# A change to a kernel

A Trainium2 kernel in Tile. Each change is traced through the code before it is run; then its result is given, and at the end why.

## The inputs

From the reference program:

~~~python
D_MODEL = 1024
BATCH = 1
SEQ = 256
DEPTH = 1
N_HEADS_A = 8
HEAD_DIM = 64
WIDTH_A = N_HEADS_A * HEAD_DIM
IDX_HEADS = 8
IDX_DIM = 64
TOPK_MAX = 256
N_HEADS_B = 8
WIDTH_B = N_HEADS_B * HEAD_DIM
N_BUCKETS = 32
MAX_DISTANCE = 128
PEER_HEADS = 8
N_KEYS = 128
N_EXPERTS = N_KEYS * N_KEYS
PEER_QDIM = 256
PEER_HALF = PEER_QDIM // 2
PEER_TOPK = 16
Q_BLOCK = 128
TOK_CHUNK = 128
EPS = 1e-6
IN_SPLIT_SIZES = (WIDTH_A, WIDTH_A, WIDTH_A,
                  IDX_HEADS * IDX_DIM, IDX_DIM, IDX_HEADS,
                  WIDTH_B, WIDTH_B, WIDTH_B,
                  D_MODEL, D_MODEL)
IN_WIDTH = 3 * WIDTH_A + IDX_HEADS * IDX_DIM + IDX_DIM + IDX_HEADS + 3 * WIDTH_B + 2 * D_MODEL
MEM_LEN = 256
CONV_CH = D_MODEL // 4
MOBA_WIDTH = D_MODEL // 2
N_MOBA_HEADS = MOBA_WIDTH // HEAD_DIM
GLA_WIDTH = D_MODEL // 4
N_GLA_HEADS = 4
GLA_DV = GLA_WIDTH // N_GLA_HEADS
GLA_DK = GLA_DV // 2
GLA_KEY_WIDTH = N_GLA_HEADS * GLA_DK
GLA_GATE_RANK = 16
GLA_CHUNK = 64
def setup_inputs(seed=0):
    out = dict(first_inputs(seed))
    for name, value in second_inputs(seed + 1).items():
        if name != "x":
            out[name + "_2"] = value
    return out
def setup_inputs(seed=0):
    import zlib
    import numpy as np
    out = dict(_drawn_inputs(seed))
    spreads = {}
    factors = {'b_ada': 3.869,
     'norm1_g': 3.13,
     'norm2_g': 2.907,
     'sc_conv_b_2': 6.102,
     'gla_b_gate_2': 8.0,
     'gla_norm_g_2': 4.015,
     'norm_xattn_g_2': 8.0,
     'norm_mem_g_2': 7.302,
     'ffn_conv_b_2': 23.552,
     'norm_ffn_g_2': 8.0}
    for name, (base, spread) in spreads.items():
        noise = np.random.default_rng([zlib.crc32(name.encode()), seed]).standard_normal(out[name].shape)
        drawn = base * np.exp(spread * noise) if base else spread * noise
        out[name] = __import__('jax').numpy.asarray(drawn.astype(out[name].dtype))
    for name, factor in factors.items():
        out[name] = (out[name] * factor).astype(out[name].dtype)
    return out
~~~

## The kernel

This version passes the check below. Parts that the changes do not touch are left out, as marked.

~~~python
import math
from contextlib import ExitStack
import numpy as np
import concourse.bass as bass
import concourse.tile as tile
from concourse import mybir
FT = mybir.dt.float32
FR = mybir.dt.float32r
BF = mybir.dt.bfloat16
U32 = mybir.dt.uint32
AF = mybir.ActivationFunctionType
OP = mybir.AluOpType
AX = mybir.AxisListType
PSUM = bass.MemoryType.PSUM
DRAM = bass.MemoryType.DRAM
T = 256
D = 1024
KT = 8
# ... lines 19 to 26 stand in the diff
ROUTE_PER = (1, 1, 2)
class Scratch:
    def __init__(self, flat):
        self.flat, self.at, self.names = flat, 0, {}
    def tile(self, shape, dtype, name=None, tag=None, bufs=1):
        key = (name, tuple(shape))
        views = self.names.setdefault(key, [])
        if len(views) < bufs:
            n = int(np.prod(shape[1:]))
            v = self.flat[:shape[0], self.at:self.at + n]
            self.at += n
            assert self.at <= self.flat.shape[1]
            if len(shape) == 3:
                v = v.rearrange("p (a b) -> p a b", b=shape[2])
            elif len(shape) == 4:
                v = v.rearrange("p (a b c) -> p a b c", b=shape[2], c=shape[3])
            views.append(v if dtype == FT else v.bitcast(dtype))
        else:
            views.append(views.pop(0))
        return views[-1]
class Turns:
    def __init__(self, scratch, turns):
        self.scratch, self.turns = scratch, turns
    def tile(self, shape, dtype, name=None, tag=None, bufs=None):
        return self.scratch.tile(shape, dtype, name="w_" + name, bufs=bufs or self.turns)
class Net:
    def __init__(self, ctx, tc, ap, dbg=None):
        self.ctx = ctx
        self.tc, self.nc, self.ap, self.dbg = tc, tc.nc, ap, dbg or (lambda *a: None)
        self.const = ctx.enter_context(tc.tile_pool(name="const", bufs=1))
        self.raw = ctx.enter_context(tc.tile_pool(name="raw", bufs=4))
        self.split_p = ctx.enter_context(tc.tile_pool(name="split", bufs=3))
        self.psp = ctx.enter_context(tc.tile_pool(name="ps", bufs=2, space=PSUM))
        self.hnp = ctx.enter_context(tc.tile_pool(name="hnp", bufs=1, side="right"))
        self.dram = ctx.enter_context(tc.tile_pool(name="dram", bufs=1, space=DRAM))
    def ps(self, shape, tag="mm"):
        return self.psp.tile(shape, FT, name="ps_" + tag, tag=tag, bufs={"acc": 4, "mm": 2, "sm": 2}[tag])
    def weights(self, src, eng="v", hl=None, behind=None):
        nc = self.nc
        raw = self.raw.tile([128, 1024], FT, name="wraw")
        nc.sync.dma_start(raw, src)
        h, l = hl or [self.split_p.tile([128, 1024], FR, name=n) for n in ("wh", "wl")]
        nc.scalar.activation(h, raw, AF.Copy)
        with self.tc.issue_after(behind.ins) if behind else ExitStack():
            (nc.vector if eng == "v" else nc.gpsimd).tensor_tensor(l, raw, h.bitcast(FT), op=OP.subtract)
        return h, l
    def hi_lo(self, name):
        return [self.hnp.tile([128, KT, T], FR, name=f"{name}{i}", tag=f"hn{i}") for i in range(2)]
    def split(self, h, l, src, chunk=512):
# ... lines 76 to 79 left out
        if len(src.shape) == 3:
            step = max(1, chunk // src.shape[2])
            for i in range(0, src.shape[1], step):
                s = slice(i, i + step)
                nc.scalar.activation(h[:, s], src[:, s], AF.Copy)
                nc.vector.tensor_tensor(l[:, s], src[:, s], h[:, s].bitcast(FT), op=OP.subtract)
        else:
            self.last_high = nc.scalar.activation(h, src, AF.Copy)
            nc.vector.tensor_tensor(l, src, h.bitcast(FT), op=OP.subtract)
    def split_scaled(self, h, l, src, g):
        nc = self.nc
        nc.scalar.activation(h, src, AF.Copy, scale=g)
        self.last_low = nc.vector.scalar_tensor_tensor(l, src, g, h.bitcast(FT), op0=OP.mult, op1=OP.subtract)
    def mm3(self, out, a, b, first, last, **kw):
        mm = self.nc.tensor.matmul
        mm(out, a[0], b[0], start=first, stop=False, **kw)
        mm(out, a[0], b[1], start=False, stop=False, **kw)
        self.last_mm = mm(out, a[1], b[0], start=False, stop=last, **kw)
    def fm_block(self, w, x, kts=KT, off=0, out=None):
        ps = self.ps([128, T]) if out is None else out
        for k in range(kts):
            o = off + k * 128
            self.mm3(ps, (w[0][:, o:o + 128], w[1][:, o:o + 128]), (x[0][:, k, :], x[1][:, k, :]),
                     k == 0, k == kts - 1)
        return ps
    def tm_block(self, src, x, ncol, engs, consume):
        per = 1024 // ncol
        ps = [self.ps([128, ncol], "acc") for _ in range(2)]
        for c in range(KT // per):
            w = self.weights(src[c], engs[c % 2])
            for i in range(per):
                k = c * per + i
                for tb in range(2):
                    t = slice(tb * 128, tb * 128 + 128)
                    self.mm3(ps[tb], (x[0][:, k, t], x[1][:, k, t]),
                             (w[0][:, i * ncol:(i + 1) * ncol], w[1][:, i * ncol:(i + 1) * ncol]),
                             k == 0, k == KT - 1)
        for tb in range(2):
            consume(tb, ps[tb])
# ... lines 119 to 141 left out
        ps = self.ps([128, 2], "sm")
        for tb in range(2):
# ... lines 144 to 156 left out
        ps = self.ps([128, 2, 128], "sm")
        for tb in range(2):
# ... lines 159 to 167 left out
    def constants(self):
# ... lines 169 to 173 left out
        self.ident = c.tile([128, 128], FT, name="ident")
        nc.vector.tensor_scalar(self.ident, diag, 0.0, None, op0=OP.is_equal)
# ... lines 176 to 180 left out
        self.vecs = c.tile([128, 7, 8], FT, name="vecs")
        self.b_ada = c.tile([128, 48], FT, name="b_ada")
        self.mod = c.tile([128, 48], FT, name="mod")
        self.gs = c.tile([128, 2, 8], FT, name="gs")
    def load_cond(self, pool):
        nc = self.nc
        row = pool.tile([1, D], FT, name="crow")
        nc.sync.dma_start(row, self.ap["c"])
        self.cond = pool.tile([128, D], FT, name="cond")
        for z in range(2):
            cs = slice(512 * z, 512 * z + 512)
            ps = self.ps([128, 512], "mm")
            nc.tensor.matmul(ps, self.ones[0:1, :], row[:, cs], start=True, stop=True)
            self.last_act = nc.scalar.activation(self.cond[:, cs], ps, AF.Silu)
        self.condd = self.dram.tile([1, D], FT, name="condd")
        nc.scalar.dma_start(self.condd, self.cond[0:1, :])
    def ada_one(self, pool, j, w=None):
        nc = self.nc
        if w is None:
            w = self.raw.tile([128, D], FT, name="wraw")
        nc.sync.dma_start(w, self.ap["w_ada"][j])
        junk = pool.tile([128, D], FT, name="junk")
        self.last_ada = nc.vector.scalar_tensor_tensor(junk, w, 1.0, self.cond, op0=OP.mult, op1=OP.mult,
                                                       accum_out=self.mod[:, j:j + 1])
    def ada_end(self, j0, j1):
        self.nc.vector.tensor_add(self.mod[:, j0:j1], self.mod[:, j0:j1], self.b_ada[:, j0:j1])
    def adaln(self, pool, y, r):
        nc = self.nc
        hl = self.hi_lo("hn2")
        for k in range(KT):
            z = pool.tile([128, T], FT, name="hn", tag="yt", bufs=2)
            nc.vector.tensor_mul(z, y[:, k], r)
            shift = self.mod[:, 24 + k:25 + k]
            nc.scalar.activation(hl[0][:, k], z, AF.Identity, bias=shift)
            nc.vector.scalar_tensor_tensor(hl[1][:, k], z, shift, hl[0][:, k].bitcast(FT), op0=OP.add, op1=OP.subtract)
        return hl
    def first_mixer(self):
        nc, tc, ap = self.nc, self.tc, self.ap
        with ExitStack() as es:
            x1 = es.enter_context(tc.tile_pool(name="x1", bufs=1, side="right"))
            x = self.x = x1.tile([128, KT, T], FT, name="x")
            P = es.enter_context(tc.tile_pool(name="m1", bufs=1))
            A = es.enter_context(tc.tile_pool(name="m1a", bufs=1))
            self.cm = P.tile([128, 256], FT, name="cm")
            nc.vector.tensor_scalar(self.cm, self.relx, 0.0, NEG, op0=OP.is_gt, op1=OP.mult)
# ... lines 226 to 229 left out
            self.load_cond(A)
            sq = P.tile([128, KT, T], FT, name="sqs", tag="bias1")
            for k in range(0, KT, 2):
# ... lines 233 to 235 left out
                    pair = nc.vector.tensor_add(sq[:, k - 2:k], sq[:, k - 2:k], sq[:, k:k + 2])
            nc.scalar.dma_start(self.vecs, self.ap["vecs"])
            nc.scalar.dma_start(self.b_ada, self.ap["b_ada"])
            self.table = self.exp_ln_table(self.last_act)
            ps = self.ps([128, T], "sm")
            for i, k in enumerate((0, 1, 4, 5)):
                nc.tensor.matmul(ps, self.ones, sq[:, k], start=i == 0, stop=i == 3)
# ... lines 243 to 338 stand in the diff
                nc.tensor.transpose(ps[:, tb], wiT[64:72, tb * 128:tb * 128 + 128], self.ident[64:72, 64:72])
            nc.vector.tensor_copy(wi, ps)
            with tc.issue_after(qi_last.ins):
                bk = P.tile([32, 384], FT, name="bk")
                nc.scalar.dma_start(bk, ap["bucket"])
                rb = P.tile([32, 8], FT, name="rb")
                nc.scalar.dma_start(rb, ap["rel_bias"])
                ps = self.ps([128, 384], "sm")
# ... lines 347 to 350 left out
                nc.scalar.dma_start(line, rr)
                rows = self.dram.tile([128, 8 * 384], FT, name="rows")[:, :]
                nc.scalar.dma_start(rows, bass.AP(tensor=line.tensor, offset=line.offset, ap=[[0, 128], [1, 8 * 384]]))
                bias = []
                for tb in range(2):
                    n = 128 * (tb + 1)
                    b = P.tile([128, 8, n], FT, name=f"bias{tb}")
# ... lines 358 to 368 stand in the diff
                    rv = rel[:, :nh * n].rearrange("p (a b) -> p a b", b=n)
                    nc.scalar.activation(rv, ps, AF.Relu)
                    for i in range(nh):
# ... lines 372 to 416 stand in the diff
            while todo:
                behind()
            self.ada_end(16, 40)
            mg = self.hi_lo("mg")
            for j2 in range(4):
                wa = self.weights(ap["w_proj"][2 * j2], "g")
                wb = self.weights(ap["w_proj"][2 * j2 + 1])
                for i in range(2):
                    j = 2 * j2 + i
                    pa = self.fm_block(wa, ya, 4, i * 512)
                    m = W.tile([128, T], FT, name="m")
                    nc.vector.tensor_mul(m, pa, sg[0][:, j])
                    pb = self.fm_block(wb, yb, 4, i * 512)
                    m2 = W.tile([128, T], FT, name="m2")
                    nc.vector.tensor_mul(m2, pb, sg[1][:, j])
# ... lines 432 to 434 left out
            gs = self.gs[:, 1]
            nc.vector.scalar_tensor_tensor(gs, self.mod[:, 32:40], 1.0, self.vecs[:, 1], op0=OP.add, op1=OP.mult)
            y2 = P.tile([128, KT, T], FT, name="y2", tag="sga")
            for j in range(8):
                ps = self.fm_block(self.weights(ap["w_out"][j]), mg)
                nc.vector.scalar_tensor_tensor(x[:, j], ps, self.mod[:, 16 + j:17 + j], x[:, j],
                                               op0=OP.mult, op1=OP.add)
                self.squares(P, tot, x, j)
                nc.vector.tensor_scalar(y2[:, j], x[:, j], gs[:, j:j + 1], None, op0=OP.mult)
            self.dbg("x_mix1", x)
            self.xd = self.dram.tile([128, KT, T], FT, name="xd")
            nc.scalar.dma_start(self.xd, x)
# ... lines 447 to 453 stand in the diff
            for i in range(per):
# ... lines 455 to 464 stand in the diff
        sts = [P.tile([128, 3, H], FT, name=f"st{tb}") for tb in range(2)]
        def group(tb, h0, ps):
            lg, st = lgs[tb], sts[tb]
            nh = ps.shape[1]
            hs = slice(h0, h0 + 2 * nh - 1, 2)
            src = logits(tb, lg, hs, ps)
            nc.vector.tensor_reduce(st[:, 0, hs], src, axis=AX.X, op=OP.max)
            nc.vector.tensor_scalar(st[:, 0, hs], st[:, 0, hs], -1.0 if scale is None else scale[:, 1, tb:tb + 1],
                                    None, op0=OP.mult)
            for i in range(nh):
                h = h0 + 2 * i
                nc.scalar.activation(lg[:, h], src[:, i], AF.Exp, bias=st[:, 0, h:h + 1],
                                     scale=1.0 if scale is None else scale[:, 0, tb:tb + 1],
                                     accum_out=st[:, 1, h:h + 1])
            nc.vector.reciprocal(st[:, 2, hs], st[:, 1, hs])
            for i in range(nh):
                h = h0 + 2 * i
                nc.vector.tensor_scalar(lg[:, h], lg[:, h], st[:, 2, h:h + 1], None, op0=OP.mult)
            if ready is None:
                todo.append((tb, hs))
            elif h0 % 2:
                todo.append((tb, slice(h0 - 1, h0 + 1)))
        for g in [slice(0, H // 2)] if ready is None else [slice(i, i + 1) for i in range(H // 2)]:
# ... lines 488 to 495 stand in the diff
            hl = range(H)[hs]
# ... lines 497 to 503 stand in the diff
                    nc.vector.tensor_copy(dst[sb][:, hs, o:o + 128], t[:, sb])
# ... lines 505 to 511 stand in the diff
        for hp in range(H // 2):
            ps = self.ps([128, T], "sm")
            for p in range(2):
                h = 2 * hp + p
# ... lines 516 to 524 stand in the diff
        for p in range(2):
            s = slice(64 * p, 64 * p + 64)
            z = self.ps([128, 384], "acc")
            nc.tensor.matmul(z[:, :256], kb[s, hp, :128], qb[s, hp], start=True, stop=True)
            self.last_mm = nc.tensor.matmul(z[:, 256:], kb[s, hp, 128:], qb[s, hp, 128:], start=True, stop=True)
            zs.append(z)
        yield
        az = W.tile([128, 2, 384], FT, name="az")
        lb = W.tile([128, 2, 384], FT, name="lb")
        l1 = W.tile([128, 2, 384], FT, name="l1")
        for p in range(2):
            nc.scalar.activation(az[:, p], zs[p], AF.Abs)
        nc.scalar.activation(az, az, AF.Exp, scale=-1.0)
        nc.scalar.activation(az, az, AF.Ln, bias=1.0)
        for p in range(2):
            nc.vector.scalar_tensor_tensor(lb[:, p], zs[p], 0.0, az[:, p], op0=OP.min, op1=OP.subtract)
# ... lines 541 to 543 left out
        up = self.upper[:, None, None, :].to_broadcast([128, 2, 2, 128])
        nc.vector.tensor_mul(diag(l1), diag(l1), up)
        yield
        pss = []
        for p in range(2):
            ps = self.ps([128, 384], "sm")
            nc.tensor.matmul(ps, self.lower, l1[:, p], start=True, stop=False, skip_group_check=True)
            self.last_mm = nc.tensor.matmul(ps[:, 128:256], self.ones, l1[:, p, 256:], start=False, stop=True,
                                            skip_group_check=True)
            pss.append(ps)
        yield
        for p in range(2):
            nc.vector.tensor_add(lb[:, p], lb[:, p], pss[p])
        self.last_stick = nc.scalar.activation(lb, lb, AF.Exp)
        nc.vector.tensor_mul(diag(lb), diag(lb), up)
        yield
        ps = self.ps([128, T], "sm")
        for p in range(2):
            s = slice(64 * p, 64 * p + 64)
            h = 2 * hp + p
            nc.tensor.matmul(ps[s], vb[:, 0, 64 * h:64 * h + 64], lb[:, p, :256], start=True, stop=False,
                             skip_group_check=True)
            self.last_mm = nc.tensor.matmul(ps[s, 128:], vb[:, 1, 64 * h:64 * h + 64], lb[:, p, 256:], start=False,
                                            stop=True, skip_group_check=True)
        yield
        self.split(yb[0][:, hp], yb[1][:, hp], ps)
    def peer(self):
        nc, tc, ap = self.nc, self.tc, self.ap
        hn = self.hn2
        P = self.ctx.enter_context(tc.tile_pool(name="p1", bufs=1))
        with ExitStack() as es:
            W = es.enter_context(tc.tile_pool(name="p1w", bufs=2))
            big = P.tile([128, 128, T], FT, name="big")
            flat = big.rearrange("p a b -> p (a b)")
            tail = Scratch(flat[:, 16384:])
# ... lines 579 to 583 left out
            ws = [self.weights(ap["peer_wq"][j], "g") for j in range(FIRST)]
            pss = [self.ps([128, T], "acc") for _ in range(FIRST)]
            for k in range(KT):
                o = slice(k * 128, k * 128 + 128)
                for ps, w in zip(pss, ws):
                    self.mm3(ps, (w[0][:, o], w[1][:, o]), (hn[0][:, k], hn[1][:, k]), k == 0, k == KT - 1)
            for j in range(16):
                ps = pss[j] if j < FIRST else self.fm_block(self.weights(ap["peer_wq"][j]), hn)
                nc.scalar.activation(q[:, j], ps, AF.Copy)
# ... lines 593 to 596 left out
            nc.gpsimd.tensor_copy(io4, io[:, :, None].to_broadcast([128, 128, 4]))
# ... lines 598 to 608 left out
            def topk(tb):
# ... lines 610 to 612 left out
                    ps = self.ps([128, 4, 128], "acc")
# ... lines 614 to 653 left out
            def gates(tb):
# ... lines 655 to 660 left out
                ps = self.ps([128, 3, 128], "sm")
                for c in range(3):
                    nc.tensor.transpose(ps[:, c], ie[:, c], self.ident)
                ts = slice(tb * 128, tb * 128 + 128)
# ... lines 665 to 695 left out
                    ps = self.ps([128, 4, 128], "sm")
# ... lines 697 to 719 left out
            acc = [self.ps([128, 2, T], "acc") for _ in range(4)]
# ... lines 721 to 725 left out
            def v_part(e, j, c, w):
                self.mm3(acc[j // 2][:, j % 2], (w[0][:, 128 * j:128 * j + 128], w[1][:, 128 * j:128 * j + 128]),
                         (c[:, 0], c[:, 1]), e == 0 and j % 2 == 0, e == 127, skip_group_check=True)
# ... lines 729 to 772 left out
    def second_mixer(self):
# ... lines 774 to 780 left out
        P = self.late
        W = Turns(P, 2)
        hl = self.h3
        wsrc = ap["w_in2"]
        nb = [0]
        ahead = []
# ... lines 787 to 790 left out
        def project(behind=None):
            w, i = load()
            ps = self.ps([128, T], ("mm", "acc", "acc")[i % 3])
            with tc.issue_after(behind.ins) if behind else ExitStack():
                return self.fm_block(w, hl, out=ps)
        for _ in range(4):
# ... lines 797 to 825 left out
        def blk(dst, rs):
            ps = ahead.pop(0) if ahead else project()
            nc.vector.tensor_mul(dst, ps[:dst.shape[0]], rs[:dst.shape[0]])
        def fm(name, n, rs):
            t = P.tile([128, n, T], FT, name=name)
            for j in range(n):
                blk(t[:, j], rs)
            return t
        def tm(name):
            t = P.tile([128, 2, 512], FT, name=name)
            self.tm_block(wsrc[nb[0]:nb[0] + 4], hl, 512, "gg",
                          lambda tb, ps: nc.scalar.activation(t[:, tb], ps, AF.Identity, scale=rc[:, tb:tb + 1]))
            nb[0] += 4
            return t
# ... lines 840 to 864 left out
        steps = self.probs(P, q, k, 8, True, [P.tile([128, 8, 128 * (tb + 1)], FT, name=f"mlg{tb}") for tb in range(2)],
# ... lines 866 to 875 left out
        for j in range(2):
# ... lines 877 to 887 left out
            pT = [next(steps) for _ in range(4 if j else 2)][-1]
# ... lines 889 to 901 left out
    def gla(self, P, W, y, lr, gq, gk):
        nc, ap = self.nc, self.ap
        L = Scratch(P.flat[:, :2 * D])
# ... lines 905 to 910 left out
        ps = self.ps([128, T], "sm")
        nc.tensor.matmul(ps, gw, lr, start=True, stop=True)
        az = P.tile([128, T], FT, name="gaz")
        b = P.tile([128, T], FT, name="gcum")
        nc.scalar.activation(az, ps, AF.Abs, bias=gb)
        nc.scalar.activation(az, az, AF.Exp, scale=-1.0)
        nc.scalar.activation(az, az, AF.Ln, bias=1.0)
        nc.vector.tensor_scalar(b, ps, gb, 0.0, op0=OP.add, op1=OP.min)
# ... lines 919 to 928 left out
        nc.scalar.activation(eb, b, AF.Exp, scale=i16)
        nc.scalar.activation(kd, b, AF.Exp, scale=-i16)
# ... lines 931 to 939 left out
        ps = self.ps([128, 2, 128], "sm")
        for tb in range(2):
# ... lines 942 to 947 left out
            ps = self.ps([128, T], "sm")
# ... lines 949 to 963 left out
        pas = [self.ps([128, 2, 64], "acc") for _ in range(4)]
# ... lines 965 to 974 left out
        po = self.ps([128, 2, 4, 64], "sm")
# ... lines 976 to 998 left out
        sg = L.tile([128, 2, 256], FT, name="gsg")
        nc.scalar.activation(sg, gvo[:, :, 256:], AF.Exp, scale=-1.0)
        nc.vector.tensor_scalar(sg, sg, 1.0, None, op0=OP.add)
# ... lines 1002 to 1007 left out
        ps = self.ps([128, 2, T], "sm")
# ... lines 1009 to 1036 left out
    def add_norm(self, x, j, ps, g, hl, tot, eng=None):
# ... lines 1038 to 1041 left out
    def xattn(self):
        nc, tc, ap = self.nc, self.tc, self.ap
        x = self.x
        P = Scratch(self.late.flat[:, 8208:16384])
        W = Turns(P, 2)
# ... lines 1047 to 1050 left out
        def ready(j):
# ... lines 1052 to 1058 left out
        *_, p = self.probs(P, q, self.mk, 4, False, [P.tile([128, 4, T], FT, name=f"xlg{tb}") for tb in range(2)],
# ... lines 1060 to 1067 left out
                ps = self.fm_block(w, y, 2, i * 256, self.ps([128, T], ("mm", "acc", "acc")[i % 3]))
                self.add_norm(x, 4 * c + i, ps, 6, *self.h5, eng=nc.gpsimd)
        self.dbg("x_xattn", x)
    def ffn(self):
# ... lines 1072 to 1074 left out
        P = Scratch(self.late.flat[:, 16384:])
        W = Turns(P, 3)
# ... lines 1077 to 1089 left out
        acc = [[self.ps([128, 512], "acc") for _ in range(2)] for _ in range(2)]
        def product(i, z, tag, behind=None):
            w = self.weights(ap["ffn_up"][2 * i + z], "vg"[z ^ (i < 2)], behind=behind)
            return self.fm_block(w, hl, out=self.ps([128, T], tag))
# ... lines 1094 to 1113 left out
        def transpose_x(tb):
            for j0 in range(0, 8, 4):
                ps = self.ps([128, 4, 128], "sm")
                for j in range(4):
                    nc.tensor.transpose(ps[:, j], x[:, j0 + j, tb * 128:tb * 128 + 128], self.ident)
                nc.scalar.activation(xt[:, tb, j0 * 128:j0 * 128 + 512], ps.rearrange("p a b -> p (a b)"), AF.Copy)
        early = [product(0, 0, "mm")]
        with tc.issue_after(self.last_mm.ins):
            sums = self.square_sum(tot)
        early.append(product(0, 1, "mm", self.last_low))
        r = self.spread(P, self.rstd(P, sums), "rstd")
        c = up(0, early)
        for i in range(1, NB - 1):
# ... lines 1127 to 1129 left out
            w = self.weights(ap["ffn_down"][i - 1])
# ... lines 1131 to 1136 left out
        two = [(i, c, self.weights(ap["ffn_down"][i], "g")) for i, c in two]
        xf = P.tile([128, 2, D], FT, name="xf")
        for tb in range(2):
            ss = W.tile([128, 4], FT, name="oss")
            for z in range(2):
                for i, c, w in two:
                    down(i, c, w, tb, z)
                cs = slice(512 * z, 512 * z + 512)
                nc.vector.tensor_add(xt[:, tb, cs], acc[tb][z], xt[:, tb, cs])
                jk = W.tile([128, 512], FT, name="ojk")
# ... lines 1147 to 1149 left out
            nc.vector.tensor_scalar(ss[:, 2:3], ss[:, 2:3], 1.0 / D, EPS, op0=OP.mult, op1=OP.add)
            self.rsqrt(W, ss[:, 3:4], ss[:, 2:3], [128, 1])
            for z in range(2):
                cs = slice(512 * z, 512 * z + 512)
                if z:
                    nc.scalar.activation(xf[:, tb, cs], xf[:, tb, cs], AF.Copy, scale=ss[:, 3:4])
# ... lines 1156 to 1165 left out
def _fm(w, cols):
    k = w.shape[0] // 128
    b = w[:, cols].reshape(k, 128, len(cols) // 128, 128)
    return b.transpose(2, 1, 0, 3).reshape(len(cols) // 128, 128, k * 128)
def _tm(w, cols):
    per = 1024 // len(cols)
    b = w[:, cols].reshape(8 // per, per, 128, len(cols))
    return b.transpose(0, 2, 1, 3).reshape(8 // per, 128, 1024)
# ... lines 1174 to 1181 left out
def prepare(inputs):
    i = {k: np.asarray(v) for k, v in inputs.items()}
    ar = np.arange
    o = {}
    o["x"] = i["x"][0].T.reshape(8, 128, 256).transpose(1, 0, 2)
    o["mem"] = i["mem_2"][0].T.reshape(8, 128, 256).transpose(1, 0, 2)
    o["c"] = i["c"]
    o["w_ada"] = i["w_ada"][0].T.reshape(48, 128, 1024)
    o["b_ada"] = _col(i["b_ada"][0])
    o["vecs"] = np.stack([_col(v) for v in (
        i["norm1_g"][0], i["norm2_g"][0], i["final_g"], i["norm_mix_g_2"][0], i["norm_xattn_g_2"][0],
        i["norm_mem_g_2"][0], i["norm_ffn_g_2"][0])], axis=1)
# ... lines 1194 to 1200 stand in the diff
    pa = _fm(i["w_proj_a"][0], ar(1024)).reshape(4, 2, 128, 512).transpose(0, 2, 1, 3)
    pb = _fm(i["w_proj_b"][0], ar(1024)).reshape(4, 2, 128, 512).transpose(0, 2, 1, 3)
    o["w_proj"] = np.stack([pa, pb], axis=1).reshape(8, 128, 1024)
    o["w_out"] = _fm(i["w_out"][0], ar(1024))
    o["peer_wq"] = _fm(i["peer_wq"][0], ar(2048))
    o["sub_keys"] = i["peer_sub_keys"][0].reshape(16, 128, 128).transpose(2, 0, 1)
    o["peer_u"] = i["peer_u"][0].reshape(128, 128, 8, 128).transpose(1, 3, 2, 0).reshape(128, 128, 1024)
    o["peer_v"] = i["peer_v"][0].reshape(128, 128, 1024).transpose(1, 0, 2)
    w = i["w_in_2"][0]
    lr = np.concatenate([ar(3072, 3088), ar(3072 - 112, 3072)])
    cv = np.concatenate([np.concatenate([ar(256 + 128 * j, 384 + 128 * j), ar(512 + 128 * j, 640 + 128 * j),
                                         ar(128 * j, 128 * j + 128)]) for j in range(2)])
    gvo = ar(768 + 1536 + 256, 768 + 1536 + 256 + 512)
    o["w_in2"] = np.concatenate([
        _fm(w, lr), _fm(w, ar(2304, 2560)), _fm(w, ar(768, 1280)), _tm(w, gvo), _fm(w, ar(1280, 1792)),
        _tm(w, ar(1792, 2304)), _fm(w, cv)])
# ... lines 1217 to 1220 left out
    o["w_out2"] = _fm(i["w_out_2"][0], ar(1024))
    o["xq"] = _fm(i["xattn_wq_2"][0], ar(256))
    wkv = i["xattn_wkv_2"][0]
    o["xkv"] = np.concatenate([_fm(wkv, ar(256)), _tm(wkv, ar(256, 512))])
    o["xo"] = _fm(i["xattn_wo_2"][0], ar(1024)).reshape(2, 4, 128, 256).transpose(0, 2, 1, 3).reshape(2, 128, 1024)
    a = np.concatenate([ar(2752), ar(2688, 2752)]).reshape(22, 1, 128)
    up = np.concatenate([a, a + 2752], 1).reshape(-1)
    o["ffn_up"] = _fm(i["ffn_w_up_2"][0], up)
# ... lines 1229 to 1233 left out
def kernel(**inputs):
    import concourse.bacc as bacc
    from concourse.bass_utils import run_bass_kernel_spmd
# ... lines 1237 to 1240 left out
    ap["out"] = nc.dram_tensor("out_0_dram", (T, D), FT, kind="ExternalOutput").ap()
    with tile.TileContext(nc) as tc, ExitStack() as ctx:
        Net(ctx, tc, ap).run()
    r = run_bass_kernel_spmd(nc, [{f"in_{k}_dram": a for k, a in arrays.items()}], core_ids=[0])
    return r.results[0]["out_0_dram"].reshape(1, T, D)
~~~

## The check

Each version is built for the chip and then run in the instruction-level simulator with its race detector on. The run must end, and the outputs must be finite and agree with the reference within bounds. A version can fail by a data race, a semaphore race, a deadlock, NaN or inf, wrong values, a read of memory that it has not written, or a refusal by the build. The simulator fills memory that was never written with NaN and refuses most reads of bytes that still belong to an earlier tile. Tile gives a tile its slot at its first write; tiles of one tag take their slots in the order in which the code first writes them, while other ready work may be reordered; a deadlock over slots is found when the kernel is built. The race detector takes semaphore waits and drains, with what follows from them, as order. Queue order serves between TensorE's matmuls and transposes, except in the row-tile case below; on another engine it does not order a compute instruction's write after an earlier compute instruction's read, whatever the distance. It also counts as data races, when nothing orders them, two engines on one PSUM bank and 32-partition quadrant, reads included; two matmuls from different row tiles of one tiling mode into one bank and quadrant; and two Pool instructions in which different Q7 cores both read or both write the same 16 partitions, the cores being counted from each operand's start partition. A wait on an engine's compute instruction covers its earlier compute instructions. Most reads of SBUF or PSUM bytes last written under another tensor's name are refused, padding included.

## Change 1, to the kernel above

~~~diff
--- before.py
+++ after.py
@@ -19,8 +19,9 @@
 EPS = 1e-6
 NEG = -3.0e38
 TAKEN = -3.4e38
-ORDER = "awawawawwawawawa"
-STICKS = "01ggg0gg1g20gg1g3g2g3gg2gg3"
+ORDER = "wawawvawavwawavwawavw"
+LOWS = "gvggvggvggvgg"
+PLAN = "ijjaaaavvvvssqksqkqksssqksssssss" + "01ggg0gg1g20gg1g3g2g3gg2gg3"
 SPLIT = 4
 FIRST = 2
 N_PRE = (33, 37, 40)
@@ -243,96 +244,137 @@
             r = P.tile([128, T], FT, name="rstd")
             n1 = Scratch(P.tile([128, 3 * T], FT, name="norm1", tag="kx"))
             ms = n1.tile([128, T], FT, name="ms")
+            rows = [Scratch(P.tile([128, 2 * D], FT, name=f"ada{i}", tag=t)) for i, t in enumerate(("sgb", "bias1"))]
+            def ada_row(k, j):
+                self.ada_one(A, j, rows[k % 2].tile([128, D], FT, name="ada", bufs=2))
             with tc.issue_after(pair.ins):
-                self.ada_one(A, 8)
+                ada_row(0, 8)
             with tc.issue_after(self.last_ada.ins):
                 mean = nc.vector.tensor_scalar(ms, ps, 1.0 / D, EPS, op0=OP.mult, op1=OP.add)
             with tc.issue_after(mean.ins):
-                self.ada_one(A, 0)
+                ada_row(0, 0)
             with tc.issue_after(self.last_ada.ins):
                 self.rsqrt(n1, r, ms, [128, T])
+            norm_exp = self.last_exp
             bg = P.tile([128, KT], FT, name="bg")
             nc.vector.scalar_tensor_tensor(bg, self.b_ada[:, 8:16], 1.0, self.vecs[:, 0], op0=OP.add, op1=OP.mult)
             xr = P.tile([128, KT, T], FT, name="xr", tag="sga")
             for k in range(0, KT, 2):
-                nc.gpsimd.tensor_tensor(xr[:, k:k + 2], x[:, k:k + 2], r[:, None, :].to_broadcast([128, 2, T]),
-                                        op=OP.mult)
+                (nc.gpsimd if k else nc.vector).tensor_tensor(
+                    xr[:, k:k + 2], x[:, k:k + 2], r[:, None, :].to_broadcast([128, 2, T]), op=OP.mult)
             hn = self.hi_lo("hn0")
             qi = P.tile([128, 4, T], FT, name="qi", tag="qx")
             ki = P.tile([128, T], FT, name="ki")
             wiT = P.tile([128, T], FT, name="wiT")
             ka = P.tile([128, 4, T], FT, name="ka", tag="kx")
+            first, parts, lows, heads = [], [], [], {}
+            known = 0
+            F = tc.tile_pool(name="m1f", bufs=1)
+            f = F.__enter__()
             spare = [P.tile([128, 2, D], FR, name=f"w0{i}", tag=t) for i, t in enumerate(("pT0", "hm1"))]
             spare = [[t[:, i] for t in spare] for i in range(2)]
             spare += [[P.tile([128, D], FR, name="w0" + t, tag=t) for t in ts]
                       for ts in (("pT1", "bias0"), ("ya0", "ya1"), ("yb0", "yb1"), ("va", "vb"))]
-            first = []
-            def first_block():
-                i = len(first)
-                w = self.weights(ap["w_in"][i], "g", spare.pop() if spare else None)
-                first.append((w, self.ps([128, T], "acc" if i < 4 else "mm" if i < 6 else "sm")))
-                for k in range(known):
-                    first_product(i, k)
-            def first_product(i, k):
-                w, ps = first[i]
+            spare += [[f.tile([128, D], FR, name=f"w0{i}{j}") for j in range(2)] for i in range(3)]
+            banks = [self.ps([128, 2, T], t) for t in ("acc", "acc", "mm", "mm", "sm")]
+            vacc = [self.ps([128, 512], "acc") for _ in range(2)]
+            nlow = iter(LOWS)
+            def product(bank, out, l, r, last):
+                if bank in heads:
+                    with tc.issue_after(heads[bank].ins):
+                        self.last_mm = nc.tensor.matmul(out, l, r, start=False, stop=last, skip_group_check=True)
+                else:
+                    heads[bank] = nc.tensor.matmul(out, l, r, start=True, stop=last, skip_group_check=True)
+            def block_part(i, k, a, b):
                 o = slice(k * 128, k * 128 + 128)
-                self.mm3(ps, (w[0][:, o], w[1][:, o]), (hn[0][:, k], hn[1][:, k]), k == 0, k == KT - 1)
-            known = 0
-            low = None
+                product(i // 2, banks[i // 2][:, i % 2], first[i][a][:, o], hn[b][:, k], a == 1 and k == KT - 1)
+            def v_part(c, a, b):
+                for k in (2 * c, 2 * c + 1):
+                    for tb in range(2):
+                        product(8 + tb, vacc[tb], hn[b][:, k, tb * 128:tb * 128 + 128],
+                                parts[c][a][:, (k % 2) * 512:(k % 2) * 512 + 512], a == 1 and k == KT - 1)
+            def flush():
+                for p in lows:
+                    p()
+                lows.clear()
             for e in ORDER:
+                if e == "a":
+                    k = known
+                    if k:
+                        ada_row(k, 8 + k)
+                        ada_row(k, k)
+                    self.ada_end(k, k + 1)
+                    nc.vector.scalar_tensor_tensor(self.gs[:, 0, k:k + 1], self.mod[:, 8 + k:9 + k],
+                                                   self.vecs[:, 0, k:k + 1], bg[:, k:k + 1], op0=OP.mult, op1=OP.add)
+                    y = P.tile([128, T], FT, name="y1", bufs=2)
+                    for t in (hn[0][:, k], y):
+                        nc.scalar.activation(t, xr[:, k], AF.Identity, scale=self.gs[:, 0, k:k + 1],
+                                             bias=self.mod[:, k:k + 1])
+                    nc.vector.tensor_tensor(hn[1][:, k], y, hn[0][:, k].bitcast(FT), op=OP.subtract)
+                    flush()
+                    for a, b in ((0, 0), (0, 1), (1, 0)):
+                        for i in range(len(first)):
+                            block_part(i, k, a, b)
+                    known += 1
+                    continue
+                c = len(parts)
+                with tc.issue_after(norm_exp.ins) if first else ExitStack():
+                    w = self.weights(ap["w_in"][len(first) if e == "w" else 9 + c], next(nlow),
+                                     spare.pop() if e == "w" else None)
                 if e == "w":
-                    first_block()
-                    continue
-                k = known
-                if k:
-                    self.ada_one(A, 8 + k)
-                    if low:
-                        low()
-                    self.ada_one(A, k)
-                self.ada_end(k, k + 1)
-                nc.vector.scalar_tensor_tensor(self.gs[:, 0, k:k + 1], self.mod[:, 8 + k:9 + k], self.vecs[:, 0, k:k + 1],
-                                               bg[:, k:k + 1], op0=OP.mult, op1=OP.add)
-                y = P.tile([128, T], FT, name="y1", bufs=2)
-                for t in (hn[0][:, k], y):
-                    nc.scalar.activation(t, xr[:, k], AF.Identity, scale=self.gs[:, 0, k:k + 1],
-                                         bias=self.mod[:, k:k + 1])
-                nc.vector.tensor_tensor(hn[1][:, k], y, hn[0][:, k].bitcast(FT), op=OP.subtract)
-                for i in range(len(first)):
-                    first_product(i, k)
-                known += 1
-            for i, (w, ps) in enumerate(first):
-                if i < 4:
-                    qi_last = nc.scalar.activation(qi[:, i], ps, AF.Copy)
-                elif i == 4:
-                    nc.scalar.activation(ki[:64], ps[:64], AF.Copy)
-                    nc.scalar.activation(ki[64:], ps[:64], AF.Copy)
-                    nc.scalar.activation(wiT[64:72], ps[64:72], AF.Copy, scale=64 ** -0.5 * 8 ** -0.5)
+                    i = len(first)
+                    first.append(w)
+                    flush()
+                    for k in range(known):
+                        block_part(i, k, 0, 0)
+                        block_part(i, k, 0, 1)
+                        lows.append(lambda i=i, k=k: block_part(i, k, 1, 0))
                 else:
-                    nc.scalar.activation(ka[:, i - 5], ps, AF.Copy)
+                    parts.append(w)
+                    flush()
+                    v_part(c, 0, 0)
+                    v_part(c, 0, 1)
+                    lows.append(lambda c=c: v_part(c, 1, 0))
+            flush()
+            F.__exit__(None, None, None)
+            for p in range(4):
+                qi_last = nc.scalar.activation((qi, ka)[p // 2][:, p % 2 * 2:p % 2 * 2 + 2], banks[p], AF.Copy)
+            ps = banks[4][:, 0]
+            nc.scalar.activation(ki[:64], ps[:64], AF.Copy)
+            nc.scalar.activation(ki[64:], ps[:64], AF.Copy)
+            nc.scalar.activation(wiT[64:72], ps[64:72], AF.Copy, scale=64 ** -0.5 * 8 ** -0.5)
+            va = P.tile([128, 2, 512], FT, name="va")
+            for tb in range(2):
+                nc.scalar.activation(va[:, tb], vacc[tb], AF.Copy)
             W = es.enter_context(tc.tile_pool(name="m1w", bufs=2))
-            wsrc = ap["w_in"]
-            nb = [8]
             todo = list(range(16, 40))
             def behind():
                 if todo:
                     self.ada_one(A, todo.pop(0))
-            def blk():
-                w = self.weights(wsrc[nb[0]], "g")
-                nb[0] += 1
-                if nb[0] > 17:
-                    behind()
-                return self.fm_block(w, hn)
-            def fm(name, n, scale=1.0):
-                t = P.tile([128, n, T], FT, name=name, tag=name[0] + "x")
-                for j in range(n):
-                    self.last_copy = nc.scalar.activation(t[:, j], blk(), AF.Copy, scale=scale)
-                return t
-            def tm(name):
-                t = P.tile([128, 2, 512], FT, name=name)
-                self.tm_block(wsrc[nb[0]:nb[0] + 4], hn, 512, "gg",
-                              lambda tb, ps: nc.scalar.activation(t[:, tb], ps, AF.Copy))
-                nb[0] += 4
-                return t
+            def blocks(j0, outs, scale=1.0, ahead=0):
+                for j, t in enumerate(outs):
+                    ps = self.fm_block(self.weights(ap["w_in"][j0 + j], "g"), hn)
+                    for _ in range(ahead):
+                        behind()
+                    yield
+                    nc.scalar.activation(t, ps, AF.Copy, scale=scale)
+                    yield
+            def chunks(j0, t):
+                pss = [self.ps([128, 512], "acc") for _ in range(2)]
+                for k in range(KT):
+                    if k % 2 == 0:
+                        w = self.weights(ap["w_in"][j0 + k // 2], "g")
+                    o = k % 2 * 512
+                    for tb in range(2):
+                        ts = slice(tb * 128, tb * 128 + 128)
+                        self.mm3(pss[tb], (hn[0][:, k, ts], hn[1][:, k, ts]), (w[0][:, o:o + 512], w[1][:, o:o + 512]),
+                                 k == 0, k == KT - 1)
+                    if k % 2:
+                        yield
+                        if k == KT - 1:
+                            for tb in range(2):
+                                nc.scalar.activation(t[:, tb], pss[tb], AF.Copy)
+                        yield
             wi = P.tile([128, 2, 8], FT, name="wi")
             ps = self.ps([128, 2, 8], "sm")
             for tb in range(2):
@@ -358,11 +400,11 @@
                     nc.scalar.dma_start(b, bass.AP(tensor=rows.tensor, offset=rows.offset + 255 - 128 * tb,
                                                    ap=[[8 * 384 - 1, 128], [384, 8], [1, n]]))
                     bias.append(b)
-            sel = []
-            for tb in range(2):
+            sel = [P.tile([128, 128 * (tb + 1)], FT, name=f"acc{tb}") for tb in range(2)]
+            def index(tb):
                 n = 128 * (tb + 1)
                 cm = self.cm[:, 256 - n:]
-                acc = P.tile([128, n], FT, name=f"acc{tb}")
+                acc = sel[tb]
                 def add(h0, ps):
                     rel = W.tile([128, 512], FT, name="rel")
                     nh = ps.shape[1]
@@ -372,45 +414,42 @@
                         h = h0 + 2 * i
                         nc.vector.scalar_tensor_tensor(acc, rv[:, i], wi[:, tb, h:h + 1], cm if h == 0 else acc,
                                                        op0=OP.mult, op1=OP.add)
-                self.scores(qi, ki, tb, n, slice(0, 4), add)
-                m8 = W.tile([128, 8], FT, name="m8")
-                for _ in range(8):
-                    nc.vector.max(out=m8, in_=acc)
-                    nc.vector.match_replace(out=acc, in_to_replace=m8, in_values=acc, imm_value=TAKEN)
-                nc.vector.tensor_scalar(acc, acc, TAKEN, -1.0e30, op0=OP.not_equal, op1=OP.mult)
-                nc.vector.tensor_add(acc, acc, cm)
-                sel.append(acc)
-            self.dbg("sel1", sel[1])
-            nc.scalar.activation(ka[:, 3], blk(), AF.Copy)
-            qa = fm("qa", 4)
-            va = tm("va")
+                def topk():
+                    m8 = W.tile([128, 8], FT, name="m8")
+                    for _ in range(8):
+                        nc.vector.max(out=m8, in_=acc)
+                        nc.vector.match_replace(out=acc, in_to_replace=m8, in_values=acc, imm_value=TAKEN)
+                    nc.vector.tensor_scalar(acc, acc, TAKEN, -1.0e30, op0=OP.not_equal, op1=OP.mult)
+                    nc.vector.tensor_add(acc, acc, cm)
+                return self.score_steps(qi, ki, tb, n, slice(0, 4), add, topk)
             def dsa(tb, lg, hs, ps):
                 d = lg[:, hs]
                 nc.vector.scalar_tensor_tensor(d, ps, 0.125, d, op0=OP.mult, op1=OP.add)
                 nc.vector.tensor_add(d, d, sel[tb][:, None, :].to_broadcast(list(ps.shape)))
                 return d
-            steps = self.probs(P, qa, ka, 8, True, bias, dsa)
-            next(steps)
-            qb = fm("qb", 4, 0.125)
-            pT = list(steps)[-1]
-            ya = [P.tile([128, 4, T], FR, name=f"ya{i}") for i in range(2)]
-            self.attend(W, ya, pT, va, 8)
-            kb = fm("kb", 4)
-            vb = tm("vb")
-            yb = [P.tile([128, 4, T], FR, name=f"yb{i}") for i in range(2)]
+            def attention():
+                pT = None
+                for pT in self.probs(P, qa, ka, 8, True, bias, dsa, fine=True):
+                    yield
+                yield from self.attend_steps(W, ya, pT, va, 8)
+            qa = P.tile([128, 4, T], FT, name="qa", tag="qx")
+            qk = P.tile([128, 2, 4, T], FT, name="qk", tag="hm1")
+            vb = P.tile([128, 2, 512], FT, name="vb")
+            ya, yb = [[P.tile([128, 4, T], FR, name=f"y{c}{i}") for i in range(2)] for c in "ab"]
             sg = [P.tile([128, 8, T], FT, name=nm) for nm in ("sga", "sgb")]
-            gates = iter([t[:, j] for t in sg for j in range(8)])
-            sticks = [self.stick(W, hp, qb, kb, vb, yb) for hp in range(4)]
-            for s in STICKS:
+            gates = blocks(29, [t[:, j] for t in sg for j in range(8)], ahead=2)
+            steps = {"i": index(0), "j": index(1), "a": blocks(13, [qa[:, j] for j in range(4)]),
+                     "q": blocks(17, [qk[:, 0, j] for j in range(4)], 0.125),
+                     "k": blocks(21, [qk[:, 1, j] for j in range(4)]), "v": chunks(25, vb), "s": attention(), "g": gates}
+            for hp in range(4):
+                steps[str(hp)] = self.stick(W, hp, qk[:, 0], qk[:, 1], vb, yb)
+            for c in PLAN:
                 with tc.issue_after(self.last_mm.ins):
-                    ps = blk() if s == "g" else next(sticks[int(s)])
-                if s == "g":
-                    nc.scalar.activation(next(gates), ps, AF.Copy)
-                else:
-                    next(sticks[int(s)], None)
+                    next(steps[c])
+                next(steps[c], None)
             mem = self.mem_prep(P)
-            for t in gates:
-                nc.scalar.activation(t, blk(), AF.Copy)
+            for _ in gates:
+                pass
             for t in sg:
                 with tc.issue_after(self.last_exp.ins), tc.issue_after(self.last_stick.ins):
                     self.last_act = nc.scalar.activation(t, t, AF.Sigmoid)
@@ -447,7 +486,7 @@
             self.table = self.exp_ln_table(self.last_act)
             self.hn2 = self.adaln(P, y2, self.spread(P, self.rstd(P, self.square_sum(tot)), "rstd"))
             self.mem_kv(P, mem)
-    def scores(self, q, k, tb, n, pairs, consume):
+    def score_steps(self, q, k, tb, n, pairs, consume, done=None):
         per = min(512 // n, pairs.stop - pairs.start)
         for g in range(pairs.start, pairs.stop, per):
             pss = [self.ps([128, per, n], "acc") for _ in range(2)]
@@ -455,10 +494,15 @@
                 for p in range(2):
                     s = slice(64 * p, 64 * p + 64)
                     kk = k[s, g + i, :n] if len(k.shape) == 3 else k[s, :n]
-                    self.nc.tensor.matmul(pss[p][:, i], q[s, g + i, tb * 128:tb * 128 + 128], kk, start=True, stop=True)
+                    self.last_mm = self.nc.tensor.matmul(pss[p][:, i], q[s, g + i, tb * 128:tb * 128 + 128], kk,
+                                                         start=True, stop=True)
+            yield
             for p in range(2):
                 consume(2 * g + p, pss[p])
-    def probs(self, P, q, k, H, causal, lgs, logits, scale=None, ready=None):
+            if done and g + per == pairs.stop:
+                done()
+            yield
+    def probs(self, P, q, k, H, causal, lgs, logits, scale=None, ready=None, fine=False):
         nc = self.nc
         dst = (P.tile([128, H, T], FT, name="pT0"), P.tile([128, H, 128 if causal else T], FT, name="pT1"))
         todo = []
@@ -488,8 +532,12 @@
             if ready is not None:
                 ready(g.start)
             for tb in range(2):
-                self.scores(q, k, tb, 128 * (tb + 1) if causal else T, g, lambda h0, ps: group(tb, h0, ps))
-        yield
+                for _ in self.score_steps(q, k, tb, 128 * (tb + 1) if causal else T, g,
+                                          lambda h0, ps: group(tb, h0, ps)):
+                    if fine:
+                        yield
+        if not fine:
+            yield
         for z, (tb, hs) in enumerate(todo):
             lg = lgs[tb]
             sbs = lg.shape[2] // 128
@@ -497,7 +545,9 @@
             t = self.ps([128, sbs, len(hl), 128], "sm" if ready is None or z % 2 == 0 else "mm")
             for sb in range(sbs):
                 for i, h in enumerate(hl):
-                    nc.tensor.transpose(t[:, sb, i], lg[:, h, sb * 128:sb * 128 + 128], self.ident)
+                    self.last_mm = nc.tensor.transpose(t[:, sb, i], lg[:, h, sb * 128:sb * 128 + 128], self.ident)
+            if fine:
+                yield
             for sb in range(sbs):
                 o = 0 if (sb == 1 and causal) else tb * 128
                 if sb and z >= SPLIT and ready is not None:
@@ -505,7 +555,10 @@
                 else:
                     nc.scalar.activation(dst[sb][:, hs, o:o + 128], t[:, sb], AF.Copy)
             yield dst
-    def attend(self, W, y, pT, v, H, scale=None):
+    def attend(self, *a):
+        for _ in self.attend_steps(*a):
+            pass
+    def attend_steps(self, W, y, pT, v, H):
         nc = self.nc
         p0, p1 = pT
         off = T - p1.shape[2]
@@ -516,9 +569,11 @@
                 s = slice(64 * p, 64 * p + 64)
                 nc.tensor.matmul(ps[s], v[:, 0, 64 * h:64 * h + 64], p0[:, h], start=True, stop=False,
                                  skip_group_check=True)
-                nc.tensor.matmul(ps[s, off:], v[:, 1, 64 * h:64 * h + 64], p1[:, h], start=False, stop=True,
-                                 skip_group_check=True)
+                self.last_mm = nc.tensor.matmul(ps[s, off:], v[:, 1, 64 * h:64 * h + 64], p1[:, h], start=False,
+                                                stop=True, skip_group_check=True)
+            yield
             self.split(y[0][:, hp], y[1][:, hp], ps)
+            yield
     def stick(self, W, hp, qb, kb, vb, yb):
         nc = self.nc
         zs = []
@@ -1194,7 +1249,7 @@
     w = i["w_in"][0]
     kiwi = np.concatenate([ar(2048, 2112), ar(2112, 2120), ar(2048, 2104)])
     o["w_in"] = np.concatenate([
-        _fm(w, ar(1536, 2048)), _fm(w, kiwi), _fm(w, ar(512, 1024)), _fm(w, ar(0, 512)), _tm(w, ar(1024, 1536)),
+        _fm(w, ar(1536, 2048)), _fm(w, ar(512, 1024)), _fm(w, kiwi), _tm(w, ar(1024, 1536)), _fm(w, ar(0, 512)),
         _fm(w, ar(2120, 2632)), _fm(w, ar(2632, 3144)), _tm(w, ar(3144, 3656)), _fm(w, ar(3656, 5704))])
     o["bucket"] = _bucket()
     o["rel_bias"] = i["rel_bias"]
~~~

### Trace

1. Hunks in order.
 - Constants: `ORDER` now mixes `w`, `a` and `v`. `LOWS` picks the engine for low parts. `PLAN` replaces `STICKS`.
 - Norm and ada: ada rows move from `raw` to `rows` (tags "sgb", "bias1").
 - First projection: nine fm blocks go into five banks `[128,2,T]`, and va into two `acc` banks. Weights of the fm blocks sit in `spare`, three pairs of them in pool `m1f`.
 - Generators: `blocks`, `chunks`, `index` and `attention`. New tile `qk` has tag "hm1". `qa`, `ya`, `yb` and `vb` move.
 - `scores` becomes `score_steps`; `probs` gains `fine`; `attend` wraps `attend_steps`.
 - `prepare`: `w_in` blocks are reordered.

2. Does the new `w_in` order match the indices? The host array is qi 0-3, ka 4-7, kiwi 8, va 9-12, qa 13-16, qb 17-20, kb 21-24, vb 25-28, gates 29-44. The code uses `len(first)` for 0-8, `9 + c` for va, `blocks(13`, `blocks(17`, `blocks(21`, `chunks(25` and `blocks(29`. Evacuation sends banks 0 and 1 to `qi[:, 0:2]` and `qi[:, 2:4]`, banks 2 and 3 to `ka`, and `banks[4][:, 0]` to ki and wiT. Every index agrees.

3. PSUM capacity. `banks` takes acc, acc, mm, mm, sm; `vacc` takes two more acc. That makes acc 4 of 4, mm 2 of 2, sm 1 of 2. `[128,2,T]` is 2·256·4 = 2048 bytes, one bank; `[128,512]` likewise. The earlier mm tiles of `load_cond` and the sm sum tile are read out without needing these banks. The slots fit.

4. Two accumulation groups share one bank. Would a second `start=True` wipe the first group's bits? The Trainium skill's PSUM page says a first matmul clears the bits of the whole bank on the quadrants it writes, and that disjoint-column groups may share a bank when only the first matmul issued there carries the flag.
 - `product` gives `start=True` only when `bank not in heads`. All others are `start=False` under `tc.issue_after(heads[bank].ins)`, a TensorE edge.
 - First `a` trip: block 0, k=0 sets head 0 over columns 0-255. Block 1's first matmul on columns 256-511 finds clear bits and overwrites.
 - Last trip: block 8 is alone in bank 4, and va keys 8 and 9 cannot equal `i // 2` in 0..4.
 - Both operands cover all 128 rows, so no row tiles differ. The flag scheme is the sanctioned idiom.

5. Are all three products added once? On `a`, every block in `first` receives (0,0), (0,1), (1,0) for the new k. On `w`, known k values receive (0,0), (0,1) at once and (1,0) through `lows`, whose lambdas bind `i=i, k=k`. `flush` runs on each trip and once after the loop, so nothing is dropped.

6. Does `v_part(c)` read `hn` too early? It reads k=2c and 2c+1, so the c-th `v` needs 2c+2 earlier `a` letters: the first comes after "wawaw", with two, and the last must follow all eight. `LOWS` has 13 letters for nine `w` and four `v`, and `spare` holds 2+4+3 = 9 pairs, so the sizes belong to those counts.

7. Who holds the reused tags?
 - "bias1": `sq`, then `rows[1]`, then bias1. `rows[1]` is first written at k=1, while the last read of `sq` feeds `ms`, which k=0 already needs. No cycle.
 - "sgb": `rows[0]`, then `sg[1]`, written by gates much later.
 - "va": weight w0va is last read by the final flush; the new `va` is first written after it.
 - "kx": `norm1`, then `ka`. "qx": `qi`, then `qa`.
 - "hm1": weight pair, then `qk` `[128,2,4,T]` of 2048 floats, the same as `[128,2,D]`. `mem_prep` comes after `PLAN`; its lines are left out.
 Each later tile's first write follows the earlier tile's last read in code order.

8. Could `qa` overwrite `qi` while the index scores need it? `PLAN` starts "ijj" before "aaaa". `index(0)`: n=128, per=4, one group, two yields, one letter. `index(1)`: n=256, per=2, two groups, four yields, two letters. All reads of qi, and `topk`, are traced before the first `a`; Tile's slot release supplies the wait.

9. Run the generators.
 - `blocks`: two yields each, so four `a`, four `q` and four `k` finish them. `chunks`: eight yields, four `v`.
 - `attention`: score yields 2+4 = 6, six todo entries times two = 12, `attend_steps` 4·2 = 8; 26 yields in all, 13 letters. The plan has s runs of 2, 1, 3 and 7: 13.
 - Each stick has five yields plus its end, three letters, and each digit appears three times.
 - The suffix has fifteen `g`; `for _ in gates` runs the sixteenth.
 `vb`, `qk`, `ya` and `yb` are therefore all complete before use.

10. PSUM held across yields. Every letter takes its two nexts together, so scores, transposes and blocks are read out before the next letter begins. `chunks` holds two acc banks over "vvvv", where no other letter intervenes. Stick holds two acc or two sm within one letter. TensorE order follows `issue_after(self.last_mm.ins)`, and every slot it waits for is freed by instructions earlier in the code, so no slot cycle forms.

11. `pT` inside `attention`: early yields carry None, the last is `dst`, and the loop variable keeps it. Callers without `fine` still see one bare yield, then one per todo entry, which fits `next(steps)` in `second_mixer`.

12. `todo` of `first_mixer`: columns 16-39 are 24 rows. `ahead=2` over gates supplies up to 32 calls, then `while todo` follows. `ada_end(16, 40)` comes after.

13. Space: `m1f` adds 3·2·4 KiB = 24 KiB and is closed before `W` opens. The printed `W` tiles are rel 2, az, lb and l1 3 each, m and m2 1 each, beside the small m8: about 13 KiB, doubled to about 26 KiB. The peak does not grow from this pool.

14. Engine legality. The Pool low parts and `xr` operate on SBUF; PSUM is read only by ScalarE or VectorE. New copies into FT tiles are fp32. The two-input VectorE operations start at partition 0 in both inputs. `row tiles` in `score_steps` still use separate `pss[p]` banks.

15. Names: `norm_exp = self.last_exp` needs `rsqrt` to set it; that body is left out. The old code reads `last_exp` only later. `rows` is rebound to a DRAM view only after the final `ada_row` call. Outside callers of `attend` are left out too, and the visible old body never used `scale`.

16. Weighing: no fault emerges from the printed lines. The riskiest new access is two accumulation groups in one PSUM bank, closed by the single head and `issue_after(heads[bank].ins)`. Residual risk lies in unseen attributes and in the slot scheduling. The forecast is that the version passes.

Verdict before the run: it passes the check (chance of passing: 77 in 100).

### Result

The version passed the check.

## Why change 1 passed

A near version read memory that it had not written, or went out of bounds:

~~~text
RuntimeError: Attempt to read data for sbuf tensor ya0_640 (id: 106) accessed memory that's potentially conflicting with
  - w0ya0_167 (line 276, 
~~~

From that version to this one:

~~~diff
--- before.py
+++ after.py
@@ -22,5 +22,5 @@
 ORDER = "wawawvawavwawavwawavw"
 LOWS = "gvggvggvggvgg"
-PLAN = "ijjaaaavvvvssqksqkqksssqkssssss" + "01ggg0gg1g20gg1g3g2g3gg2gg3"
+PLAN = "ijjaaaavvvvssqksqkqksssqksssssss" + "01ggg0gg1g20gg1g3g2g3gg2gg3"
 SPLIT = 4
 FIRST = 2
~~~

`PLAN` decides how far each generator runs, and nothing in the loop checks that one has finished: `next(steps[c], None)` passes silently over an end, and an unfinished generator other than `gates` is simply left.

`attention()` is the generator that the near version cuts short. Score steps yield 2 for the first token block and 4 for the second. The six `todo` entries yield twice each with `fine`, 12 in all. `attend_steps` yields 2 for each of four head pairs, 8. That is 26 yields. Each letter makes two `next` calls, so 13 `s` are needed, and `PLAN` has 2+1+3+7 = 13. The 26th call runs the last `self.split(y[0][:, hp], y[1][:, hp], ps)`.

The near version's tail has one `s` fewer: 12 letters, 24 calls. By this count it stops after pair 2's split, so `ya[0][:, 3]` and `ya[1][:, 3]` are never written. `fm_block(wa, ya, 4, i * 512)` still reads k=3, where the slot holds the early weight given tag "ya0" in `spare`. The message names exactly that pair, `ya0_640` against `w0ya0_167`. The rule, that most reads of bytes still belonging to an earlier tile are refused, comes from the check, and the message shows it for this read; the count comes from the code.

On a chip. No chip run of this version is shown, and a pass in the simulator leaves that open.

The trace in hindsight. Step 9 decided it: its count of 26 yields and 13 letters is the one the near version breaks by a single letter. Step 16 named the shared PSUM banks as the riskiest access instead; the near run shows that the `PLAN` count has no letter to spare for `attention()`.

No step's conclusion is false. In step 7, `w0va` is the high part of block 3, so its last read is in the last `a` trip and not in the final flush itself; the order that the step claims still holds.

The pass settles, for the simulator, the doubts over slot scheduling, space and `self.last_exp`. Step 15 rested on left-out lines for `rsqrt` and other callers of `attend`, and step 13 on the printed `W` tiles only.

To carry over. When straight-line code becomes generators driven by a fixed schedule string, count each generator's yields against its letters times the calls per letter, and check that the last call reaches the final write, above all where the output tile reuses an earlier tile's slot.
